# A change to a kernel

A Trainium2 kernel in raw Bass. Each change is traced through the code before it is run; then its result is given, and at the end why.

## The inputs

From the reference program:

~~~python
D_MODEL = 1024
BATCH = 1
SEQ = 256
DEPTH = 2
HEAD_DIM = 64
N_SB_HEADS = 12
SB_WIDTH = N_SB_HEADS * HEAD_DIM
N_MEM_HEADS = 4
MEM_WIDTH = N_MEM_HEADS * HEAD_DIM
MEM_TOKENS = 256
MIX_WIDTH = SB_WIDTH + MEM_WIDTH
POOL_WINDOWS = (2, 4, 8, 16)
N_POOL_GROUPS = len(POOL_WINDOWS)
POOL_WIDTH = SB_WIDTH
POOL_GROUP = POOL_WIDTH // N_POOL_GROUPS
D_FF = -(-8 * D_MODEL // (3 * 256)) * 256
SB_BLOCK = 128
N_A_LAYERS = DEPTH // 2
N_B_LAYERS = DEPTH - N_A_LAYERS
EPS = 1e-6
DEPTH_2 = 1
N_HEADS_A = 8
N_IDX_HEADS = 8
IDX_DIM = 32
TOPK_TOKENS = 256
N_HEADS_B = 8
N_KV_GROUPS_B = 2
HEADS_PER_GROUP = N_HEADS_B // N_KV_GROUPS_B
CMP_BLOCK = 32
CMP_STRIDE = 16
CMP_HIDDEN = 128
SLC_BLOCK = 64
N_SLC_BLOCKS = 16
WINDOW = 512
FORCED_SCORE = 1.0e4
N_BUCKETS = 32
MAX_DISTANCE = 128
D_FF_2 = 4 * D_MODEL
Q_BLOCK_A = 128
Q_BLOCK_B = 64
W_QA = N_HEADS_A * HEAD_DIM
W_KA = HEAD_DIM
W_VA = HEAD_DIM
W_QI = N_IDX_HEADS * IDX_DIM
W_KI = IDX_DIM
W_WI = N_IDX_HEADS
def setup_inputs(seed=0):
    out = dict(first_inputs(seed))
    for name, value in second_inputs(seed + 1).items():
        if name != "x":
            out[name + "_2"] = value
    return out
def setup_inputs(seed=0):
    import zlib
    import numpy as np
    out = dict(_drawn_inputs(seed))
    spreads = {}
    factors = {'mem_norm': 8.0,
     'kv_norm': 2.841,
     'b_norm_mix': 4.897,
     'norm_mix_2': 3.283,
     'cmp_pe_k_2': 8.0,
     'cmp_pe_v_2': 3.078,
     'norm_mlp_2': 3.141,
     'norm_final_2': 2.727}
    for name, (base, spread) in spreads.items():
        noise = np.random.default_rng([zlib.crc32(name.encode()), seed]).standard_normal(out[name].shape)
        drawn = base * np.exp(spread * noise) if base else spread * noise
        out[name] = __import__('jax').numpy.asarray(drawn.astype(out[name].dtype))
    for name, factor in factors.items():
        out[name] = (out[name] * factor).astype(out[name].dtype)
    return out
~~~

## The kernel

This version passes the check below. Parts that the changes do not touch are left out, as marked.

~~~python
import math
from contextlib import ExitStack
import numpy as np
import concourse.bass as bass
from concourse import mybir
S = 256
D = 1024
P = 128
KC = D // P
FF1 = 2816
FF2 = 4096
SB = 768
HD = 64
UNIT = 2048
# ... lines 15 to 23 left out
JOBS = [("in", 4, 2, "act"), ("mem_a", 2, 1, "act"), ("mem_b", 2, 1, "act"), ("a_out", 4, 2, "dve"),
# ... lines 25 to 28 left out
        ("branch_a", 2, 2, "dve"), ("out2", 4, 2, "dve"), ("up2", 16, 8, "dve"), ("down2", 16, 2, "dve")]
U0, G0, EMPTIED_BY, PAIR = {}, {}, [], []
_u = 0
for _n, _c, _g, _e in JOBS:
    U0[_n], G0[_n] = _u, len(EMPTIED_BY)
    _u += _c
    EMPTIED_BY += [_e] * _g
# ... lines 36 to 46 stand in the diff
          "norm_mlp_2", "final_norm"]
GCOL = {n: 8 * i for i, n in enumerate(GAMMAS)}
NGROW = 8 * len(GAMMAS) + SB // P
NORMS = ["a_mix", "mem", "a_ffn", "b_mix", "b_ffn", "final1", "mix2", "mlp2", "final2"]
NORM = {n: i for i, n in enumerate(NORMS)}
SET = {n: i for i, n in enumerate(["a_mix", "mem", "a_ffn", "b_mix", "b_ffn", "mix2", "branches", "mlp2"])}
HALF = {n: i for i, n in enumerate(["in", "a_out", "a_down", "q", "b_out", "b_down", "branch_a", "out2", "down2"])}
A0 = {"mem_a": 0, "mem_b": 4, "nsa": 8, "dsa": 24}
O0 = {"mem_a": 0, "sb": 2, "mem_b": 8, "nsa": 10, "dsa": 14}
def build(nc, A):
# ... lines 57 to 59 left out
    with ctx:
        def sem(name):
            return ctx.enter_context(nc.semaphore(name))
        first = (nc.sbuf_base + 511) // 512 * 512
        plan = {"at": 0}
        def place(name, cols, dt=fp32, at=None):
# ... lines 66 to 72 left out
        x_sb = place("x_sb", 2 * D)
        a_both = place("a_both", 2 * KC * S, f32r)
        a_hi, a_lo = a_both[:, 0:KC * S], a_both[:, KC * S:2 * KC * S]
        m_hi = place("m_hi", KC * S, f32r)
        m_lo = place("m_lo", KC * S, f32r)
        ident = place("ident", P)
# ... lines 79 to 82 left out
        h_hi = place("h_hi", 32 * S, f32r)
        h_lo = place("h_lo", 32 * S, f32r)
        r2 = plan["at"]
        xn = place("xn", 2 * D)
        kvm = place("kvm", 2 * 2 * 512)
# ... lines 88 to 98 left out
        mlp_a = place("mlp_a", 2 * 1024, at=r2)
        mlp_b = place("mlp_b", 2 * 1024, at=work_b)
# ... lines 101 to 140 left out
        s_hi, s_lo, s_mm = sem("hi_split"), sem("lo_split"), sem("unit_multiplied")
        s_gact, s_gdve = sem("groups_emptied_act"), sem("groups_emptied_dve")
# ... lines 143 to 146 left out
        s_ssq, s_rst, s_half, s_sig = sem("squares_summed"), sem("rms_inverted"), sem("half_multiplied"), sem("gates_ready")
# ... lines 148 to 150 left out
        s_gfin, s_tin, s_sbc = sem("final_gamma_loaded"), sem("table_inputs_loaded"), sem("sb_consts_loaded")
# ... lines 152 to 160 left out
        s_sg, s_hb, s_ht, s_hhi, s_hlo = (sem(n) for n in ("gate_act", "hidden", "hidden_transposed",
# ... lines 162 to 172 left out
        s_idr = sem("identity_rounded")
        s_fin, s_fin1, s_fin2 = sem("final_rows"), sem("last_rows_dve"), sem("last_rows_act")
        s_mean, s_root = sem("first_sums_added"), sem("root_taken")
        s_dup = sem("keys_copied")
# ... lines 177 to 184 stand in the diff
        def last_sum(T, n):
            at = (2 * n + T, 210)[n == 2]
            return tiny[:, at:at + 1]
        def tok(t, cols, T):
            return t[:, T * cols:(T + 1) * cols]
# ... lines 190 to 193 left out
        def bank(b, lo=0, hi=512):
            return ps[:, b, lo:hi]
        def both(t, cols, lo, n=512):
            return t[:, 0:2 * cols].rearrange("p (t n) -> p t n", t=2)[:, :, lo:lo + n]
        def pair_banks(q, lo=0, hi=512):
            return ps[:, 2 * q:2 * q + 2, lo:hi]
        def quad_banks(k, lo=0, hi=512):
            return ps[:, 4 * k:4 * k + 4, lo:hi]
        def slot(t, k, lo=0, hi=1024):
            return t[:, 1024 * k + lo:1024 * k + hi]
        def slices(t):
            return t.rearrange("p (s n) -> p s n", n=S)
        def ring(t, u):
            return t[:, (u % NRAW) * UNIT:(u % NRAW + 1) * UNIT]
        sb_tri, sb_ones = sbc[:, 0:P], sbc[:, P:2 * P]
# ... lines 209 to 214 stand in the diff
        nmax = [tiny[:, 16 + 2 * n:18 + 2 * n] for n in range(2)]
        rsum = [tiny[:, 20 + 2 * n:22 + 2 * n] for n in range(2)]
        rrec = [tiny[:, 24 + 2 * n:26 + 2 * n] for n in range(2)]
        cmx, csum, crec = (tiny[:, 32 + 16 * n:48 + 16 * n] for n in range(3))
# ... lines 219 to 245 left out
        def mem_probs(stage, h, lo=0, hi=512):
            return memP[stage][:, 512 * h + lo:512 * h + hi]
        def mem_probsT(h, lo=0, hi=512):
            return (pb, pt)[h // 2][:, 512 * (h % 2) + lo:512 * (h % 2) + hi]
        def sb_half(t, p, e, lo=0, hi=384):
# ... lines 251 to 256 left out
        def _(sp):
# ... lines 258 to 261 left out
            def in_half(nb, sem_):
                sp.dma_start(raw[:, 0:UNIT].rearrange("p (k n) -> p k n", k=2)[:, :, 512 * nb:512 * nb + 512],
                             A["in"][0:P, :].rearrange("p (k n) -> p k n", k=2)[:, :, 512 * nb:512 * nb + 512])\
                    .then_inc(sem_, 16)
# ... lines 266 to 312 left out
            for T in range(2):
                sp.wait_ge(s_fin1, T + 1)
                sp.wait_ge(s_fin2, T + 1)
                sp.dma_start(A["out"][T * P:(T + 1) * P, :], tok(xn, D, T)).then_inc(s_out, 16)
            sp.wait_ge(s_out, 32)
        @block.gpsimd
        def _(pool):
            nc.gpsimd.memset(ident[:, :], 1.0).then_inc(s_idn, 1)
# ... lines 321 to 327 left out
            pool.wait_ge(s_tin, 16)
            for n, (lo, hi) in enumerate(BUCKETS):
                nc.gpsimd.tensor_copy(stage[0:16, TABLE_J0 + lo:TABLE_J0 + hi],
                                      relT[0:16, n:n + 1].broadcast_to([16, hi - lo])).then_inc(s_tab, 1)
# ... lines 332 to 337 stand in the diff
            pool.dma_start(strip[:, :].rearrange("p (h c) -> p h c", h=16),
                           bass.AP(A["table"].tensor, 0, [[1, P], [512, 16], [1, 384]])).then_inc(s_strip, 16)
            pool.dma_start(caus[:, :], A["causal"]).then_inc(s_strip, 16)
            for n, kv in enumerate(("k", "v")):
# ... lines 342 to 344 left out
            def copied(dst, src, step, n):
                s_, d_ = both(front, W_FRONT, src, 1), both(dup, 768, dst, P)
# ... lines 347 to 349 left out
            pool.wait_ge(s_gact, emptied(G0["front"] + 1, "act"))
            copied(X_KC, C_KC + HD, -HD, HD)
            copied(X_VC, C_VC + HD, -HD, HD)
            pool.wait_ge(s_gact, emptied(G0["front"] + 2, "act"))
# ... lines 354 to 356 left out
            pool.wait_ge(s_gact, emptied(G0["front_rest"], "act"))
# ... lines 358 to 368 left out
            pool.wait_ge(s_hlo, 29)
            pool.dma_start(gfin[:, :], A["norm_final_2"].partition_broadcast(P)).then_inc(s_gfin, 16)
        @block.scalar
        def _(act):
# ... lines 373 to 379 left out
            def split_hi(us, i=0, n=UNIT):
                act.wait_ge(s_raw[us % NRAW], 16 * (us // NRAW + 1) + 16 * i)
                if not (isinstance(i, int) and us + 4 * i < NRAW):
                    act.wait_ge(s_mm, 4 * i + us - NRAW + 1)
                A_(ring(w_hi, us)[:, 0:n], ring(raw, us)[:, 0:n], ACT.Copy).then_inc(s_hi, 1)
# ... lines 385 to 393 left out
            def transposed_hi(k, dsts, banks):
                for r in banks:
                    act.wait_ge(s_tp, 4 * k + r + 1)
                    for j in range(2):
                        for g, hi in dsts:
                            c = 2 * r + j
                            src = bank(4 + r, S * j, S * j + S)
                            if g is None:
                                ins = A_(ch(hi, c), src, ACT.Copy)
# ... lines 403 to 409 stand in the diff
                transposed_hi(SET[set_], dsts, (0, 1))
                if rows_first:
                    split_hi(U0[following] + 1)
# ... lines 413 to 421 stand in the diff
                    ins = A_(mem_probs(stage, h, S * T, S * T + S), bank(MEM_L[h // 2] + h % 2, S * T, S * T + S), ACT.Exp,
                             bias=m_max[h][:, T:T + 1], accum_out=m_sum[h][:, T:T + 1])
                ins.then_inc(s_e, 1)
            def mem_copy(stage, p):
                act.wait_ge(s_pt, A0[stage] + 2 * p + 1)
                A_(mem_probsT(2 * p), bank(MEM_L[p]), ACT.Copy).then_inc(s_ptc, 1)
            def mem_hi(stage, p):
                pair_hi((O0[stage] + p, 6 + p), s_pv, A0[stage] + 2 * p + 2, a_hi if stage == "mem_a" else m_hi)
            def pair_hi(end, sem_, val, into=m_hi):
                o, c = end
                act.wait_ge(sem_, val)
                A_(ch(into, c), bank(out_bank(o), 0, S), ACT.Copy).then_inc(s_ohi, 1)
            act.wait_ge(s_gamT, 1)
            A_(gam[:, 0:NGROW], bank(0, 0, NGROW), ACT.Copy).then_inc(s_gam, 1)
# ... lines 436 to 442 left out
            def empty_group(g, view, norm, func=ACT.Copy, hi=512):
                act.wait_ge(s_rst, NORM["mix2" if norm == "front" else norm] + 1)
# ... lines 445 to 449 left out
            def part_hi(n, us=0):
# ... lines 451 to 455 left out
                A_(w_hi[:, v], raw[:, v], ACT.Copy).then_inc(s_hi if n == 3 else s_inh, 1)
# ... lines 457 to 475 left out
            A_(ident_r[:, :], ident[:, :], ACT.Copy).then_inc(s_idr, 1)
# ... lines 477 to 483 left out
            act.wait_ge(s_rst, 1)
# ... lines 485 to 489 left out
            for r in range(4):
                act.wait_ge(s_pool, r + 1)
                A_(poolT[0:96, 512 * r:512 * r + 512], ps[0:96, 4 + r, :], ACT.Copy).then_inc(s_poolc, 1)
            def grouped_hi(c):
                act.wait_ge(s_grp, c + 1)
                g = 8 * len(GAMMAS) + c
                A_(ch(a_hi, c), bank(c % 2, 0, S), ACT.Copy, scale=gam[:, g:g + 1]).then_inc(s_ghi, 1)
            def q_copy(k, dst, b, scale):
                act.wait_ge(s_qk, k + 1)
                A_(dst, bank(b), ACT.Copy, scale=scale).then_inc(s_qkc, 1)
# ... lines 500 to 513 left out
            mem_copy("mem_a", 1)
            grouped_hi(5)
            mem_hi("mem_a", 0)
            act.wait_ge(s_mm, U0["mem_b"] + 2)
# ... lines 518 to 557 stand in the diff
            for j in range(2, 10):
                split_hi(U0["a_down"] + j)
            split_hi(U0["a_down"] + 10)
            enter_norm("b_mix", "a_down", "b_mix", [(GCOL["kv_norm"], a_hi)], "kv")
            def query_rows_hi():
                for c in range(KC):
                    if c % 2 == 0:
                        act.wait_ge(s_nlo, 4 * SET["b_mix"] + c // 2 + 1)
                    g = GCOL["b_norm_mix"] + c
# ... lines 567 to 589 left out
            A_(sb_neg_r[:, :].rearrange("p (z n) -> p z n", z=2), sb_neg, ACT.Copy).then_inc(s_neg, 1)
# ... lines 591 to 630 left out
            split_hi(U0["b_out"] + 2)
            sb_hi(5)
            mem_copy("mem_b", 0)
            mem_exps("mem_b", 2)
            mem_exps("mem_b", 3)
            mem_copy("mem_b", 1)
# ... lines 637 to 643 stand in the diff
            enter_norm("final1", "b_down", "mix2", [(GCOL["norm_mix_2"], a_hi)], "front")
            split_hi(U0["front"] + 3)
            act.wait_ge(s_fin, 1)
            squares("mix2", x_sb, 0)
            squares("mix2", x_sb, 1)
            split_hi(U0["front"] + 4)
            act.preload_act_table(ACT.Exp)
            def front_block(job, b, done, col, n=512):
                act.wait_ge(s_mm, done)
# ... lines 653 to 658 left out
            def cmp_copy(n):
                act.wait_ge(s_mm, U0[("cmp_k", "cmp_v")[n]] + 1)
                A_(acc[:, 256 * n:256 * n + 256], ps[0:60, 7, 256 * n:256 * n + 256], ACT.Copy).then_inc(s_acc, 1)
            def x2_hi(n):
                act.wait_ge(s_x2p, n + 1)
                A_(x2(n, 0), x2_tokens(n), ACT.Copy).then_inc(s_x2h, 1)
# ... lines 665 to 670 left out
            A_(peT, bank(4, 0, 32), ACT.Copy).then_inc(s_pec, 1)
# ... lines 672 to 687 left out
            act.wait_ge(s_gact, emptied(G0["front_rest"], "act"))
# ... lines 689 to 693 left out
            A_(gth, ga2, ACT.Exp, scale=-2.0).then_inc(s_tanh, 1)
# ... lines 695 to 701 left out
            A_(vcmp, bank(7, 128, 256), ACT.Copy).then_inc(s_cmpc, 1)
# ... lines 703 to 713 left out
            for p in range(n + 3):
                if 2 <= p < n + 2:
                    act.wait_ge(s_pv, a0 + 2 * p - 6)
                    for e in range(2):
                        act.wait_ge(s_pt, a0 + 2 * p - 3 + e)
                        A_(probT_of(p - 2, e), bank(TB + e, 0, 384), ACT.Copy).then_inc(s_ptc, 1)
# ... lines 720 to 730 left out
                if p == 1:
                    q_copy(17, ch(TT, 2, 2), 7, HD ** -0.5)
                    act.wait_ge(s_cpt, 1)
                    A_(pct[:, :], bank(6), ACT.Copy).then_inc(s_cptc, 1)
# ... lines 735 to 740 left out
            act.wait_ge(s_gact, emptied(G0["gates"] + 3, "act"))
            for n in (1, 0):
                v = both(gates, 2 * D, D * n, D)
                A_(v, v, ACT.Sigmoid).then_inc(s_sig, 1)
            presplit("branch_a")
            split_hi(U0["out2"])
            transposed_hi(SET["branches"], [(None, a_hi)], (0, 1))
            split_hi(U0["out2"] + 1)
            transposed_hi(SET["branches"], [(None, a_hi)], (2, 3))
            rest("out2", 4)
            enter_norm("mlp2", "out2", "mlp2", [(GCOL["norm_mlp_2"], a_hi)], "up2")
            def up2(bs, i, qs=(0, 1)):
                b_of = bs + 2 * i
# ... lines 754 to 760 stand in the diff
            up2(1, 0, (1,))
            with act.Fori(0, 2) as i:
                up2(2, i)
                up2(3, i)
            up2(6, 0)
            up2(7, 0)
            rest("down2", 16)
            act.preload_act_table(ACT.Sqrt)
            def last_squares(T):
# ... lines 770 to 773 left out
                act.wait_ge(s_ssq, NORM["final2"] + 2 * T + n + 1)
                act.wait_ge(s_mean, T + 1)
                A_(t1[:, T:T + 1], last_sum(T, n), ACT.Sqrt, bias=var[:, T:T + 1]).then_inc(s_root, 1)
            def last_rows(T):
                act.wait_ge(s_rst, NORM["final2"] + T + 1)
                act.wait_ge(s_xg, 2 * T + len(LAST_COLUMNS[T]))
                v = tok(xn, D, T)[:, 640:1024]
                A_(v, v, ACT.Copy, scale=rst["final2"][:, T:T + 1]).then_inc(s_fin2, 1)
# ... lines 782 to 786 left out
        def _(dve):
# ... lines 788 to 793 left out
            def split_lo(us, i=0, n=UNIT):
                dve.wait_ge(s_hi, us + 1 + 4 * i)
                V.tensor_tensor(ring(w_lo, us)[:, 0:n], ring(raw, us)[:, 0:n],
                                ring(w_hi, us)[:, 0:n].bitcast(fp32), ALU.subtract).then_inc(s_lo, 1)
# ... lines 798 to 803 left out
            def inverse_rms(name, tile=None):
                at = slice(0, 2) if tile is None else slice(tile, tile + 1)
                y, v, g, e = rst[name][:, at], var[:, at], t1[:, at], t2[:, at]
                dve.wait_ge(s_ssq, NORM[name] + 1 + (tile or 0))
                link(V.scalar_tensor_tensor(v, ssq[:, 0:2][:, at], EPS, ssq[:, 2:4][:, at], ALU.add, ALU.add))
                link(V.tensor_scalar(y.bitcast(i32), v.bitcast(i32), -0.5, float(0x5F3759DF), ALU.mult, ALU.add))
                link(V.scalar_tensor_tensor(g, v, -0.5, y, ALU.mult, ALU.mult))
                for step in range(3):
                    link(V.tensor_tensor(e, g, y, ALU.mult))
                    ins = V.scalar_tensor_tensor(y, e, 1.5, y, ALU.add, ALU.mult)
                    if step < 2:
                        ins.then_inc(s_dve, 1)
                        chain[0] += 1
                        link(V.scalar_tensor_tensor(g, e, 1.5, g, ALU.add, ALU.mult))
                return ins
            def transposed_lo(k, dsts, banks):
                for r in banks:
                    dve.wait_ge(s_nhi, 4 * k + r + 1)
                    for j in range(2):
                        for g, hi, lo in dsts:
                            c = 2 * r + j
                            src, h = bank(4 + r, S * j, S * j + S), ch(hi, c).bitcast(fp32)
                            if g is None:
                                ins = V.tensor_tensor(ch(lo, c), src, h, ALU.subtract)
                            else:
                                ins = V.scalar_tensor_tensor(ch(lo, c), src, gam[:, g + c:g + c + 1], h,
                                                             ALU.mult, ALU.subtract)
                    ins.then_inc(s_nlo, 1)
            def half_done(name, nb, units):
                if nb == 0:
                    dve.wait_ge(s_half, HALF[name] + 1)
                else:
# ... lines 836 to 841 stand in the diff
                if sum_first:
                    add_to_x(prev, units, 0)
                split_lo(U0[following])
                if not sum_first:
                    add_to_x(prev, units, 0)
                transposed_lo(SET[set_], dsts, (0,))
                if following in QUADS:
                    transposed_lo(SET[set_], dsts, (1,))
                    add_to_x(prev, units, 1)
                else:
                    add_to_x(prev, units, 1)
# ... lines 853 to 860 stand in the diff
                V.tensor_tensor(ch(lo, c), bank(out_bank(o), 0, S), ch(hi, c).bitcast(fp32),
                                ALU.subtract).then_inc(s_olo, 1)
            def marked(ins):
                chain[0] += 1
# ... lines 865 to 886 left out
            V.tensor_tensor(stack, ident[0:60, 0:30], ident[0:60, 30:60], ALU.add).then_inc(s_stk, 1)
# ... lines 888 to 908 left out
            inverse_rms("a_mix").then_inc(s_rst, 1)
# ... lines 910 to 915 left out
            inverse_rms("mem").then_inc(s_rst, 1)
            presplit("mem_b")
            presplit("a_out")
            def grouped_lo(c):
                dve.wait_ge(s_ghi, c + 1)
                g = 8 * len(GAMMAS) + c
                V.scalar_tensor_tensor(ch(a_lo, c), bank(c % 2, 0, S), gam[:, g:g + 1], ch(a_hi, c).bitcast(fp32),
                                       ALU.mult, ALU.subtract).then_inc(s_glo, 1)
# ... lines 924 to 937 left out
            mem_copy("mem_a", 1)
            grouped_lo(5)
            mem_lo("mem_a", 0)
# ... lines 941 to 980 stand in the diff
            rest("a_down", 11)
            enter_norm("b_mix", "a_down", 11, "b_mix", [(GCOL["kv_norm"], a_hi, a_lo)], "kv")
            split_lo(U0["kv"] + 3)
            for c in range(KC):
                if c % 2 == 0:
                    dve.wait_ge(s_qnh, c // 2 + 1)
                g = GCOL["b_norm_mix"] + c
                ins = V.scalar_tensor_tensor(ch(m_lo, c), bank(4 + c // 2, S * (c % 2), S * (c % 2) + S), gam[:, g:g + 1],
                                             ch(m_hi, c).bitcast(fp32), ALU.mult, ALU.subtract)
# ... lines 990 to 996 left out
            def q_copy(k, dst, b):
                dve.wait_ge(s_qk, k + 1)
                V.tensor_scalar(dst, bank(b), HD ** -0.5, None, ALU.mult).then_inc(s_qkd, 1)
# ... lines 1000 to 1006 left out
            def sb_plus(p, heads=(0, 1)):
                for e in heads:
# ... lines 1009 to 1011 left out
                    V.scalar_tensor_tensor(sb_half(sbL, p, e), bank(SB_BANK[p % 3] + e, 0, 384), 0.0,
                                           sb_half(sbE, p, e), ALU.max, ALU.add).then_inc(s_sbl, 1)
# ... lines 1014 to 1049 left out
            def final_rows(name, dst, load_no, sem_):
# ... lines 1051 to 1057 left out
            dve.wait_ge(s_rst, NORM["final1"] + 1)
# ... lines 1059 to 1062 left out
            V.tensor_tensor(rst["front"], rst["mix2"], rst["final1"], ALU.mult).then_inc(s_rst, 1)
# ... lines 1064 to 1066 left out
            def x2_assemble(n):
                dve.wait_ge(s_x2t, n + 1)
                for par in range(2):
                    for g in range(2):
# ... lines 1071 to 1075 left out
                        dst = pb[64 * par:64 * par + 64, 480 * n:480 * n + 480]\
# ... lines 1077 to 1079 left out
            def x2_lo(n):
                dve.wait_ge(s_x2h, n + 1)
                V.tensor_tensor(x2(n, 1), x2_tokens(n), x2(n, 0).bitcast(fp32), ALU.subtract).then_inc(s_x2, 1)
# ... lines 1083 to 1089 left out
            dve.wait_ge(s_gact, emptied(G0["front"] + 2, "act"))
# ... lines 1091 to 1165 left out
            V.tensor_tensor(pc_v, pc_v, per_row(cmx), ALU.subtract).then_inc(s_clm, 1)
# ... lines 1167 to 1227 left out
            for nb in range(2):
                v = gv[:, :, D + 512 * nb:D + 512 * nb + 512]
                V.tensor_tensor(v, v, pair_banks(PAIR[G0["branch_b"] + nb]), ALU.mult).then_inc(s_gdve, 1)
            split_lo(U0["out2"])
            dve.wait_ge(s_sig, 2)
            for nb in range(2):
# ... lines 1234 to 1236 left out
                V.tensor_tensor(va, va, pair_banks(PAIR[G0["branch_a"] + nb]), ALU.mult).then_inc(s_gdve, 1)
                dve.wait_ge(s_gdve, emptied(G0["branch_a"] + nb, "dve"))
                V.tensor_tensor(va, va, vb, ALU.add).then_inc(s_mx, 1)
                if nb:
                    split_lo(U0["out2"] + 1)
                transposed_lo(SET["branches"], [(None, a_hi, a_lo)], (2 * nb, 2 * nb + 1))
            rest("out2", 4)
            enter_norm("mlp2", "out2", 4, "mlp2", [(GCOL["norm_mlp_2"], a_hi, a_lo)], "up2")
            dve.wait_ge(s_rst, NORM["mlp2"] + 1)
            link(V.tensor_tensor(rms2, rst["mlp2"], rst["mlp2"], ALU.mult))
            def up2(bs, i, qs=(0, 1)):
# ... lines 1248 to 1254 stand in the diff
                V.tensor_tensor(slices(t), quad_banks(bs % 2, 0, S), slices(slot(mlp_b, bs % 2)), ALU.add).then_inc(s_gdve, 1)
                dve.wait_ge(s_gdve, emptied(G0["up2"] - 1, "dve") + b_of + 1)
                V.scalar_tensor_tensor(t, t, 0.0, t, ALU.max, ALU.mult).then_inc(s_gh, 1)
                dve.wait_ge(s_hhi, 22 + b_of + 1)
                cols = bass.ds(1024 * bs + 2048 * i, 1024)
                V.tensor_tensor(h_lo[:, cols], t, h_hi[:, cols].bitcast(fp32), ALU.subtract).then_inc(s_hlo, 1)
            up2(0, 0, (1, 2))
            up2(1, 0, (1,))
# ... lines 1263 to 1269 left out
            def last_add(T, n):
# ... lines 1271 to 1278 left out
                V.scalar_tensor_tensor(v, src, rms2[:, T:T + 1], v, ALU.mult, ALU.add).then_inc(s_xadd, 1)
            def last_gamma(T, n):
                dve.wait_ge(s_xadd, 2 * T + n + 1)
                cols = slice(*LAST_COLUMNS[T][n])
                V.tensor_tensor(tok(xn, D, T)[:, cols], tok(x_sb, D, T)[:, cols], gfin[:, cols], ALU.mult)\
                    .then_inc(s_xg, 1)
            def last_mean(T):
                n = len(LAST_COLUMNS[T]) - 1
                dve.wait_ge(s_ssq, NORM["final2"] + 2 * T + n)
# ... lines 1288 to 1290 left out
                else:
                    V.tensor_scalar(var[:, 0:1], last_sum(0, 0), EPS, None, ALU.add).then_inc(s_mean, 1)
            def last_rows(T):
# ... lines 1294 to 1297 left out
                dve.wait_ge(s_ssq, NORM["final2"] + 2 * T + n + 1)
# ... lines 1299 to 1303 left out
                V.tensor_tensor(y, e, g, ALU.mult).then_inc(s_rst, 1)
                dve.wait_ge(s_rst, NORM["final2"] + T + 1)
# ... lines 1306 to 1316 left out
        def _(pe):
            MM = nc.tensor.matmul
            def group_free(g):
                for q in PAIRS[g]:
                    pair_free(g, q)
            def pair_free(g, q):
                before = [h for h in range(g) if q in PAIRS[h]]
                if before:
                    e = EMPTIED_BY[before[-1]]
                    pe.wait_ge(s_gact if e == "act" else s_gdve, emptied(before[-1], e))
# ... lines 1327 to 1340 left out
            def block_unit(us, i, q, g, parts, wd=512, nk=4, before=None, need=None):
                pe.wait_ge(s_lo, us + 1 + 4 * i)
                mult_pieces(us, [(nk * q + k, 2 * PAIR[g], wd, wd * k) for k in range(nk)], parts, 0, KC - 1,
                            before, need).then_inc(s_mm, 1)
            def wide_job(name, n, parts, c0=0, before=None, need=None, tail=None, inside=None, between=None,
# ... lines 1346 to 1360 left out
                def right_free(also):
                    def call():
                        group_free(g + 1)
                        if also:
                            also()
                    return call
                def part_ready(n, also):
                    def call():
                        pe.wait_ge(*((s_lo, 1) if n == 3 else (s_ino, n + 1)))
                        if also:
                            also()
# ... lines 1372 to 1393 left out
                if by_tile:
                    for j in (n - 2, n - 1):
                        pe.wait_ge(s_lo, U0[name] + j + 1)
                    for T in range(2):
                        for i, (lo, hi) in enumerate(LAST_COLUMNS[T]):
                            for j in (n - 2, n - 1):
                                for k in range(2):
                                    c = c0 + 2 * j + k
                                    cols = slice(D * k + lo, D * k + hi)
# ... lines 1403 to 1420 left out
            def block_job(name, n, parts, before=None, need=None):
                for b in range(n):
                    group_free(G0[name] + b)
                    for q in range(2):
                        block_unit(U0[name] + 2 * b + q, 0, q, G0[name] + b, parts,
                                   before=before if b + q == 0 else None, need=need if b == 0 else None)
            def normed(set_):
                seen = set()
                def need(c):
                    if c // 2 not in seen:
                        seen.add(c // 2)
                        pe.wait_ge(s_nlo, 4 * SET[set_] + c // 2 + 1)
                return need
# ... lines 1434 to 1441 left out
            def x_flips(prev, nb):
                def call():
                    pe.wait_ge(s_gdve, emptied(G0[prev] + nb, "dve"))
                    flips(lambda T: tok(x_sb, D, T), (2 * nb, 2 * nb + 1))
                return call
            MH, AH, HH = (m_hi, m_lo), (a_hi, a_lo), (h_hi, h_lo)
# ... lines 1448 to 1454 left out
            nc.tensor.transpose(bank(0, 0, NGROW), gamrow[0:NGROW, :], ident[0:NGROW, 0:NGROW]).then_inc(s_gamT, 1)
# ... lines 1456 to 1464 left out
            def in_piece(j, nb, k):
                return mult_pieces(U0["in"] + j, [(2 * j + k, 2 * PAIR[G0["in"] + nb], 512, D * k + 512 * nb)], AH, 0, KC - 1,
                                   need=in_need)
            def first_piece(us, n):
                c, b = 2 * us + n % 2, 2 * PAIR[G0["in"] + n // 2]
                cols = slice(FIRST_PARTS[n], FIRST_PARTS[n] + 512)
# ... lines 1471 to 1506 left out
            pe.wait_ge(s_gact, emptied(G0["in"] + 1, "act"))
# ... lines 1508 to 1585 left out
            pe.wait_ge(s_gact, emptied(G0["mem_a"], "act"))
# ... lines 1587 to 1612 left out
            wide_job("a_out", 4, AH, need=mixed_a, inside=x_flips("a_out", 0))
            both_parts = a_both[:, :].rearrange("p (z c n) -> p z c n", z=2, n=S)
            def slices_piece(us, i, c, k, which):
                cols = [slice(512 * (c % 4) + P * s, 512 * (c % 4) + P * s + P) for s in range(4)]
# ... lines 1617 to 1629 left out
            def first_block(name, set_, prev, turned=None):
                need, us, g = normed(set_), U0[name], G0[name]
                left = PAIR[G0[prev]]
                halves = [(2 * q, 2 * q + 1) for q in (left, 1 - left)]
                pair_free(g, left)
                pe.wait_ge(s_lo, us + 1)
                for c in range(4):
                    if c == 3:
                        x_flips(prev, 1)()
                    need(c)
                    slices_piece(us, 0, c, 0, halves[0])
                pair_free(g, 1 - left)
                for c in range(4):
                    ins = slices_piece(us, 0, c, 0, halves[1])
                ins.then_inc(s_mm, 1)
                pe.wait_ge(s_lo, us + 2)
                for c in range(4, 8):
                    need(c)
                    if c == 6 and turned:
                        turned()
                    ins = slices_piece(us + 1, 0, c, 0, range(4))
                ins.then_inc(s_mm, 1)
            def blocks_loop(name, bs, i):
                b_of = bs + 2 * i
                if isinstance(b_of, int):
                    group_free(G0[name] + bs)
# ... lines 1656 to 1701 stand in the diff
            def b_round(r, after):
                def call():
                    pe.wait_ge(s_gact, after)
                    if r < 4:
                        pe.wait_ge(s_qnl, r + 1)
                    t, c0 = B_ROUNDS[r]
                    two_chunks(ROUND_BANK[r], lambda c, T: srcs[t](c0 + c, T))
                return call
# ... lines 1710 to 1714 left out
            wide_job("q", 4, MH, need=lambda c: pe.wait_ge(s_qnl, c // 2 + 1), before={0: {1: b_round(0, keys_in), 3: b_round(1, keys_in)},
# ... lines 1716 to 1771 left out
            def out_piece(c):
# ... lines 1773 to 1775 left out
                if c % 2 == 0:
                    pe.wait_ge(s_lo, U0["b_out"] + c // 2 + 1)
# ... lines 1778 to 1807 left out
            out_columns(1, 1).then_inc(s_mm, 1)
            pe.wait_ge(s_lo, U0["b_out"] + 4)
            pe.wait_ge(s_olo, O0["nsa"])
            out_columns(3, 0).then_inc(s_half, 1)
# ... lines 1812 to 1819 stand in the diff
                                              src[:, cols * T + src_col:cols * T + src_col + P], ident[:, :])
                return ins
            def cmp_flips():
                pe.wait_ge(s_gact, emptied(G0["front"] + 1, "act"))
                pe.wait_ge(s_ind, 64)
                nc.tensor.transpose(bank(4, 0, 32), per, ident[0:32, 0:32]).then_inc(s_peT, 1)
# ... lines 1826 to 1867 left out
            def index_inputs():
                pe.wait_ge(s_gact, emptied(G0["front"] + 2, "act"))
# ... lines 1870 to 1923 left out
            for b in range(3):
                group_free(G0["front"] + b)
                for q in range(2):
                    block_unit(U0["front"] + 2 * b + q, 0, q, G0["front"] + b, AH,
                               before={(0, 0): {2: x_flips("b_down", 1)}, (2, 0): {2: cmp_flips, 3: cmp_flips_exchanged}}.get((b, q)),
                               need=normed("mix2") if b == 0 else None)
# ... lines 1930 to 2002 left out
            pe.wait_ge(s_gact, emptied(G0["front_a"], "act"))
# ... lines 2004 to 2031 left out
            def mix_flips(nb):
                def call():
                    pe.wait_ge(s_mx, nb + 1)
                    flips(lambda T: tok(gates, 2 * D, T), (2 * nb, 2 * nb + 1))
# ... lines 2036 to 2055 left out
            wide_job("down2", 16, HH, need=lambda c: pe.wait_ge(s_hlo, 22 + c // 4 + 1), by_tile=True)
# ... lines 2057 to 2062 left out
FIRST_PARTS = (0, 1024, 512, 1536)
# ... lines 2064 to 2069 left out
LAST_COLUMNS = (((0, 512), (512, 1024)), ((0, 512), (512, 768), (768, 1024)))
# ... lines 2071 to 2169 left out
~~~

## The check

Each version is built for the chip and then run in the instruction-level simulator with its race detector on. The run must end, and the outputs must be finite and agree with the reference within bounds. A version can fail by a data race, a semaphore race, a deadlock, NaN or inf, wrong values, a read of memory that it has not written, or a refusal by the build. The simulator fills memory that was never written with NaN and refuses most reads of bytes that still belong to an earlier tile. The race detector takes semaphore waits and drains, with what follows from them, as order. Queue order serves between TensorE's matmuls and transposes, except in the row-tile case below; on another engine it does not order a compute instruction's write after an earlier compute instruction's read, whatever the distance. It also counts as data races, when nothing orders them, two engines on one PSUM bank and 32-partition quadrant, reads included; two matmuls from different row tiles of one tiling mode into one bank and quadrant; and two Pool instructions in which different Q7 cores both read or both write the same 16 partitions, the cores being counted from each operand's start partition. A wait on an engine's compute instruction covers its earlier compute instructions. Most reads of SBUF or PSUM bytes last written under another tensor's name are refused, padding included.

## Change 1, to the kernel above

~~~diff
--- before.py
+++ after.py
@@ -36,11 +36,14 @@
     for _k in range(_g):
         PAIR.append(0 if _n == "gates" or not PAIR else (2, 0)[_k] if _n == "branch_b" else 1 - PAIR[-1])
 PAIRS = [(q,) for q in PAIR]
-QUADS = ("up2",)
+QUADS = ("a_gu", "b_gu", "up2")
 for _n, _c, _g, _e in JOBS:
     for _k in range(_g):
         if _n in QUADS:
             PAIRS[G0[_n] + _k] = ((0, 1), (2, 3))[_k % 2]
+        if _n in ("a_down", "b_down"):
+            PAIR[G0[_n] + _k] = 2 + _k
+            PAIRS[G0[_n] + _k] = (2 + _k,)
 def emptied(g, engine):
     return EMPTIED_BY[:g + 1].count(engine)
 GAMMAS = ["mem_norm", "a_norm_mix", "a_norm_ffn", "kv_norm", "b_norm_mix", "b_norm_ffn", "norm_mix_2",
@@ -177,8 +180,8 @@
         s_idn = sem("identity_built")
         s_last, s_xadd, s_xg = sem("last_products"), sem("last_added"), sem("last_times_gamma")
         s_ind = sem("cmp_inputs_loaded")
-        s_gm = sem("gated_product")
-        s_gh, s_cor = sem("hidden_squared"), sem("corrections_copied")
+        s_gm, s_up = sem("gate_normed"), sem("gate_times_up")
+        s_gh, s_rT, s_rb, s_cor = (sem(n) for n in ("hidden_squared", "rms_turned", "rms_rows_ready", "corrections_copied"))
         s_stk, s_acc, s_hid = sem("stack_ready"), sem("cmp_products_copied"), sem("cmp_hidden")
         s_wi, s_gbe, s_cau = sem("index_weights"), sem("head_gate_exps"), sem("index_masked")
         s_peT, s_pec, s_x2t = sem("embeddings_transposed"), sem("embeddings_copied"), sem("cmp_tokens_transposed")
@@ -209,6 +212,7 @@
         sb_neg = sbc[:, 512:1024].rearrange("p (z n) -> p z n", z=2)[:, :, P:2 * P]
         ssq, var, t1, t2 = tiny[:, 0:4], tiny[:, 4:6], tiny[:, 6:8], tiny[:, 208:210]
         rst = {n: tiny[:, 160 + 2 * i:162 + 2 * i] for i, n in enumerate(NORMS + ["front"])}
+        rms_rows = kvm[:, 0:S]
         rms2 = tiny[:, 212:214]
         memP = {"mem_a": memPA, "mem_b": memPB}
         m_max, m_sum, m_rec = ([tiny[:, 184 + 8 * k + 2 * h:186 + 8 * k + 2 * h] for h in range(4)] for k in range(3))
@@ -332,6 +336,7 @@
             pool.wait_ge(s_tab, 1 + len(BUCKETS))
             pool.dma_start(A["table"], stage[0:16, 0:512]).then_inc(s_tabd, 16)
             pool.wait_ge(s_mm, U0["b_down"] + 1)
+            pool.wait_ge(s_hlo, 22)
             pool.dma_start(gfin[:, :], A["final_norm"].partition_broadcast(P)).then_inc(s_gfin, 16)
             pool.wait_ge(s_mm, U0["b_down"] + 11)
             pool.wait_ge(s_tabd, 16)
@@ -403,7 +408,7 @@
                             else:
                                 ins = A_(ch(hi, c), src, ACT.Copy, scale=gam[:, g + c:g + c + 1])
                     ins.then_inc(s_nhi, 1)
-            def enter_norm(norm, prev, set_, dsts, following, rows_first=False):
+            def enter_norm(norm, prev, set_, dsts, following, rows_first=False, squares_first=False):
                 split_hi(U0[following])
                 if not rows_first:
                     split_hi(U0[following] + 1)
@@ -413,9 +418,12 @@
                 act.wait_ge(s_gdve, emptied(G0[prev], "dve"))
                 squares(norm, x_sb, 0)
                 transposed_hi(SET[set_], dsts, (2, 3))
-                split_hi(U0[following] + 2)
+                if not squares_first:
+                    split_hi(U0[following] + 2)
                 act.wait_ge(s_gdve, emptied(G0[prev] + 1, "dve"))
                 squares(norm, x_sb, 1)
+                if squares_first:
+                    split_hi(U0[following] + 2)
             def mem_exps(stage, h):
                 act.wait_ge(s_m, A0[stage] + h + 1)
                 for T in range(2):
@@ -518,40 +526,37 @@
             empty_group(G0["mem_b"], both(kvm[:, 1024:2048], 512, 0), "mem")
             mem_hi("mem_a", 1)
             rest("a_out", 4)
+            def rms_rows_copy(n):
+                act.wait_ge(s_rT, n)
+                A_(rms_rows, bank(4, 0, S), ACT.Copy).then_inc(s_rb, 1)
             def corrections(job, counted, bs, b_of):
                 if not isinstance(b_of, int) or b_of >= 2:
                     act.wait_ge(s_gdve, emptied(G0[job] - 1, "dve") + b_of - 1)
                 A_(slices(slot(mlp_b, bs % 2)), quad_banks(bs % 2, S, 2 * S), ACT.Copy).then_inc(s_cor, 1)
             def gated_act(name, done, norm):
-                def body(bs, i, last=False, final=False, entry=False):
+                def body(bs, i, final=False, entry=False):
                     b_of = bs + 2 * i
-                    if not last:
-                        for q in range(1 if entry else 0, 1 if final else 2):
-                            split_hi(U0[name] + 2 * bs + 2 + q, i)
-                        if entry:
-                            act.wait_ge(s_rst, NORM[norm] + 1)
-                        act.wait_ge(s_mm, U0[name] + 2 * bs + 2 + 4 * i)
-                        if not isinstance(b_of, int) or b_of >= 2:
-                            act.wait_ge(s_gdve, emptied(G0[name] - 1, "dve") + b_of - 1)
-                        for T in range(2):
-                            g0 = 1024 * (bs % 2) + 256 * T
-                            ins = A_(mlp_a[:, g0:g0 + 256], bank(2 * PAIR[G0[name] + bs] + T, 0, 256), ACT.Sigmoid,
-                                     scale=rst[norm][:, T:T + 1])
-                        ins.then_inc(s_sg, 1)
-                        if final:
-                            split_hi(U0[name] + 2 * bs + 3)
-                    if last or not isinstance(b_of, int) or b_of >= 1:
-                        b = bs - 1
-                        act.wait_ge(s_ht, done + b + 1 + 2 * i)
-                        A_(h_hi[:, bass.ds(512 * b + 1024 * i, 512)], bank(4 + b % 2), ACT.Copy).then_inc(s_hhi, 1)
+                    if entry:
+                        rms_rows_copy(done // 11 + 1)
+                    for q in range(1 if entry else 0, 1 if final else 2):
+                        split_hi(U0[name] + 2 * bs + 2 + q, i)
+                    act.wait_ge(s_mm, U0[name] + 2 * bs + 2 + 4 * i)
+                    if not isinstance(b_of, int) or b_of >= 2:
+                        act.wait_ge(s_hb, done + b_of - 1)
+                    corrections(name, done, bs, b_of)
+                    act.wait_ge(s_gm, done + b_of + 1)
+                    A_(slot(mlp_b, bs % 2, 0, 512), slot(mlp_a, bs % 2, 0, 512), ACT.Sigmoid).then_inc(s_sg, 1)
+                    if final:
+                        split_hi(U0[name] + 2 * bs + 3)
+                    act.wait_ge(s_hb, done + b_of + 1)
+                    A_(h_hi[:, bass.ds(512 * bs + 1024 * i, 512)], slot(mlp_a, bs % 2, 512, 1024), ACT.Copy).then_inc(s_hhi, 1)
                 body(0, 0, entry=True)
                 with act.Fori(0, 4) as i:
                     body(1, i)
                     body(2, i)
                 body(9, 0)
                 body(10, 0, final=True)
-                body(11, 0, last=True)
-            enter_norm("a_ffn", "a_out", "a_ffn", [(GCOL["a_norm_ffn"], a_hi)], "a_gu")
+            enter_norm("a_ffn", "a_out", "a_ffn", [(GCOL["a_norm_ffn"], a_hi)], "a_gu", squares_first=True)
             act.wait_ge(s_tabd, 16)
             act.preload_act_table(ACT.Sigmoid)
             gated_act("a_gu", 0, "a_ffn")
@@ -637,7 +642,7 @@
             mem_hi("mem_b", 0)
             split_hi(U0["b_out"] + 3)
             mem_hi("mem_b", 1)
-            enter_norm("b_ffn", "b_out", "b_ffn", [(GCOL["b_norm_ffn"], a_hi)], "b_gu", rows_first=True)
+            enter_norm("b_ffn", "b_out", "b_ffn", [(GCOL["b_norm_ffn"], a_hi)], "b_gu", rows_first=True, squares_first=True)
             act.preload_act_table(ACT.Sigmoid)
             gated_act("b_gu", 11, "b_ffn")
             rest("b_down", 11)
@@ -754,7 +759,7 @@
                 for q in qs:
                     split_hi(U0["up2"] + 2 * bs + 2 + q, i)
                 act.wait_ge(s_mm, U0["up2"] + 2 * bs + 2 + 4 * i)
-                corrections("up2", 0, bs, b_of)
+                corrections("up2", 22, bs, b_of)
                 act.wait_ge(s_gh, b_of + 1)
                 A_(h_hi[:, bass.ds(1024 * bs + 2048 * i, 1024)], slot(mlp_a, bs % 2), ACT.Copy).then_inc(s_hhi, 1)
             up2(0, 0, (1, 2))
@@ -836,6 +841,13 @@
                     dve.wait_ge(s_mm, U0[name] + units)
             def add_to_x(name, units, nb):
                 half_done(name, nb, units)
+                if name in ("a_down", "b_down"):
+                    for T in range(2):
+                        v = tok(x_sb, D, T)[:, 512 * nb:512 * nb + 512]
+                        ins = V.scalar_tensor_tensor(v, bank(2 * PAIR[G0[name] + nb] + T), rst[name[0] + "_ffn"][:, T:T + 1], v,
+                                                     ALU.mult, ALU.add)
+                    ins.then_inc(s_gdve, 1)
+                    return
                 v = x_sb[:, :].rearrange("p (t n) -> p t n", t=2)[:, :, 512 * nb:512 * nb + 512]
                 V.tensor_tensor(v, v, pair_banks(PAIR[G0[name] + nb]), ALU.add).then_inc(s_gdve, 1)
             def enter_norm(norm, prev, units, set_, dsts, following, sum_first=False):
@@ -853,8 +865,11 @@
                     transposed_lo(SET[set_], dsts, (1,))
                 split_lo(U0[following] + 1)
                 transposed_lo(SET[set_], dsts, (2, 3))
+                if following in ("a_gu", "b_gu"):
+                    inverse_rms(norm).then_inc(s_rst, 1)
                 split_lo(U0[following] + 2)
-                inverse_rms(norm).then_inc(s_rst, 1)
+                if following not in ("a_gu", "b_gu"):
+                    inverse_rms(norm).then_inc(s_rst, 1)
             def pair_lo(end, hi=m_hi, lo=m_lo):
                 o, c = end
                 dve.wait_ge(s_ohi, o + 1)
@@ -941,40 +956,35 @@
             mem_lo("mem_a", 1)
             rest("a_out", 4)
             def gated_dve(name, done, norm):
-                def body(bs, i, last=False, final=False, entry=False):
+                def body(bs, i, entry=False):
                     b_of = bs + 2 * i
-                    if not last:
-                        for q in range(1 if entry else 0, 1 if final else 2):
-                            split_lo(U0[name] + 2 * bs + 2 + q, i)
-                        dve.wait_ge(s_sg, done + b_of + 1)
-                        q = PAIR[G0[name] + bs]
-                        g, h = (t[:, 1024 * (bs % 2):1024 * (bs % 2) + 512] for t in (mlp_a, mlp_b))
-                        def times(dst, lo, sem_):
-                            for T in range(2):
-                                ins = V.scalar_tensor_tensor(dst[:, 256 * T:256 * T + 256], bank(2 * q + T, lo, lo + 256),
-                                                             rst[norm][:, T:T + 1], g[:, 256 * T:256 * T + 256],
-                                                             ALU.mult, ALU.mult)
-                            ins.then_inc(sem_, 1)
-                        times(g, 0, s_gm)
-                        dve.wait_ge(s_gm, done + b_of + 1)
-                        if not isinstance(b_of, int) or b_of >= 2:
-                            dve.wait_ge(s_ht, done + b_of - 1)
-                        times(h, 256, s_gdve)
-                        if final:
-                            split_lo(U0[name] + 2 * bs + 3)
-                    if last or not isinstance(b_of, int) or b_of >= 1:
-                        b = bs - 1
-                        dve.wait_ge(s_hhi, done + b + 1 + 2 * i)
-                        cols = bass.ds(512 * b + 1024 * i, 512)
-                        V.tensor_tensor(h_lo[:, cols], bank(4 + b % 2), h_hi[:, cols].bitcast(fp32), ALU.subtract)\
-                            .then_inc(s_hlo, 1)
+                    if not entry:
+                        split_lo(U0[name] + 2 * bs + 2, i)
+                    c_, t = slot(mlp_b, bs % 2), slot(mlp_a, bs % 2)
+                    g, h = t[:, 0:512], t[:, 512:1024]
+                    if entry:
+                        dve.wait_ge(s_rb, done // 11 + 1)
+                    dve.wait_ge(s_cor, done + b_of + 1)
+                    if not isinstance(b_of, int) or b_of >= 2:
+                        dve.wait_ge(s_hhi, done + b_of - 1)
+                    V.tensor_tensor(slices(t), quad_banks(bs % 2, 0, S), slices(c_), ALU.add).then_inc(s_gdve, 1)
+                    dve.wait_ge(s_gdve, emptied(G0[name] - 1, "dve") + b_of + 1)
+                    V.tensor_tensor(slices(g), slices(g), rms_rows.unsqueeze(1).broadcast_to([P, 2, S]), ALU.mult).then_inc(s_gm, 1)
+                    dve.wait_ge(s_gm, done + b_of + 1)
+                    V.tensor_tensor(h, h, g, ALU.mult).then_inc(s_up, 1)
+                    dve.wait_ge(s_up, done + b_of + 1)
+                    dve.wait_ge(s_sg, done + b_of + 1)
+                    V.tensor_tensor(h, h, c_[:, 0:512], ALU.mult).then_inc(s_hb, 1)
+                    split_lo(U0[name] + 2 * bs + 3, i)
+                    dve.wait_ge(s_hhi, done + b_of + 1)
+                    cols = bass.ds(512 * bs + 1024 * i, 512)
+                    V.tensor_tensor(h_lo[:, cols], h, h_hi[:, cols].bitcast(fp32), ALU.subtract).then_inc(s_hlo, 1)
                 body(0, 0, entry=True)
                 with dve.Fori(0, 4) as i:
                     body(1, i)
                     body(2, i)
                 body(9, 0)
-                body(10, 0, final=True)
-                body(11, 0, last=True)
+                body(10, 0)
             enter_norm("a_ffn", "a_out", 4, "a_ffn", [(GCOL["a_norm_ffn"], a_hi, a_lo)], "a_gu")
             dve.wait_ge(s_tabd, 16)
             gated_dve("a_gu", 0, "a_ffn")
@@ -1248,7 +1258,7 @@
                 b_of = bs + 2 * i
                 for q in qs:
                     split_lo(U0["up2"] + 2 * bs + 2 + q, i)
-                dve.wait_ge(s_cor, 0 + b_of + 1)
+                dve.wait_ge(s_cor, 22 + b_of + 1)
                 if not isinstance(b_of, int) or b_of >= 2:
                     dve.wait_ge(s_hhi, 22 + b_of - 1)
                 t = slot(mlp_a, bs % 2)
@@ -1656,46 +1666,26 @@
                 else:
                     pe.wait_ge(s_gdve, emptied(G0[name] - 1, "dve") + b_of - 1)
                 slices_block(name, bs, i)
+            def rms_flips(norm):
+                def call():
+                    pe.wait_ge(s_rst, NORM[norm] + 1)
+                    for T in range(2):
+                        ins = nc.tensor.transpose(bank(4, P * T, P * T + P), rst[norm][:, T:T + 1].broadcast_to([P, P]),
+                                                  ident[:, :])
+                    ins.then_inc(s_rT, 1)
+                return call
             def gated_pe(name, done, set_, prev):
-                need = normed(set_)
-                def mult(bs, i):
-                    b_of = bs + 2 * i
-                    if isinstance(b_of, int):
-                        group_free(G0[name] + bs)
-                    else:
-                        pe.wait_ge(s_gdve, emptied(G0[name] - 1, "dve") + b_of - 1)
-                    start = isinstance(b_of, int) and bs == 0
-                    for q in range(2):
-                        block_unit(U0[name] + 2 * bs + q, i, q, G0[name] + bs, AH,
-                                   before={2: x_flips(prev, 1)} if start and q == 0 else None,
-                                   need=need if start else None)
-                def flip(bs, i, bound=False):
-                    b_of = bs + 2 * i
-                    pe.wait_ge(s_gdve, emptied(G0[name] - 1, "dve") + b_of + 1)
-                    if not isinstance(b_of, int) or b_of >= 2 or done:
-                        if not (isinstance(b_of, int) and done + b_of < 2):
-                            pe.wait_ge(s_hlo, done + b_of - 1)
-                    h = mlp_b[:, 1024 * (bs % 2):1024 * (bs % 2) + 512]
-                    for c in range(2):
-                        for T in range(2):
-                            ins = nc.tensor.transpose(bank(4 + bs % 2, S * c + P * T, S * c + P * T + P),
-                                                      h[:, 256 * T + P * c:256 * T + P * c + P], ident[:, :])
-                    ins.then_inc(s_ht, 1)
-                mult(0, 0)
-                mult(1, 0)
-                flip(0, 0)
+                first_block(name, set_, prev, rms_flips(set_))
+                pe.wait_ge(s_rb, done // 11 + 1)
+                blocks_loop(name, 1, 0)
                 with pe.Fori(0, 4) as i:
-                    mult(2, i)
-                    flip(1, i)
-                    mult(3, i)
-                    flip(2, i)
-                mult(10, 0)
-                flip(9, 0)
-                return lambda: flip(10, 0)
-            a_last_flip = gated_pe("a_gu", 0, "a_ffn", "a_out")
+                    blocks_loop(name, 2, i)
+                    blocks_loop(name, 3, i)
+                blocks_loop(name, 10, 0)
+            gated_pe("a_gu", 0, "a_ffn", "a_out")
             def hidden(done):
                 return lambda c: pe.wait_ge(s_hlo, done + c // 2 + 1)
-            wide_job("a_down", 11, HH, need=hidden(0), between=a_last_flip, inside=x_flips("a_down", 0))
+            wide_job("a_down", 11, HH, need=hidden(0), inside=x_flips("a_down", 0))
             block_job("kv", 3, AH, before={2: x_flips("a_down", 1)}, need=normed("b_mix"))
             srcs = {"q": lambda c, T: tok(qB, D, T)[:, P * c:P * c + P],
                     "k": lambda c, T: tok(kvB, 2 * SB, T)[:, P * c:P * c + P], "m": mem_keys(1)}
@@ -1812,8 +1802,8 @@
             out_columns(2, 1).then_inc(s_mm, 1)
             out_columns(3, 1, (0,), x_flips("b_out", 0))
             out_columns(3, 1, (1,)).then_inc(s_mm, 1)
-            b_last_flip = gated_pe("b_gu", 11, "b_ffn", "b_out")
-            wide_job("b_down", 11, HH, need=hidden(11), between=b_last_flip, inside=x_flips("b_down", 0))
+            gated_pe("b_gu", 11, "b_ffn", "b_out")
+            wide_job("b_down", 11, HH, need=hidden(11), inside=x_flips("b_down", 0))
             def flip128(b, col, src, cols, src_col):
                 for T in range(2):
                     ins = nc.tensor.transpose(bank(b, col + P * T, col + P * T + P),
~~~

### Trace

1. Hunks in order.
- QUADS gains a_gu and b_gu, on quads (0,1)/(2,3). a_down and b_down move to pairs 2 and 3, banks 4-7.
- Semaphores s_up, s_rT and s_rb are new, and s_gm is renamed. `rms_rows` is kvm[:, 0:256].
- Pool's gfin load gains `s_hlo, 22`.
- ACT's enter_norm may run squares before `split_hi(+2)`.
- The ACT body becomes corrections, sigmoid into mlp_b, and a copy to h_hi. s_cor is offset by 22 in up2.
- add_to_x scales by rst for the down jobs. DVE's inverse_rms moves ahead of `split_lo(+2)` for the gated jobs.
- The DVE body is rewritten in place on mlp_a.
- PE uses first_block, rms_flips and blocks_loop. The hidden flips and `between` go.

2. Arithmetic. A group holds 256 gate and 256 up columns, as the old reads `bank(.., 0, 256)` and `times(h, 256, ..)` show. Slices 0 and 1 are gate, slices 2 and 3 are up. So `t[:, 0:512]` is gate and `t[:, 512:1024]` is up, features on partitions and 256 tokens each. h_hi at 512*bs is then chunks 2bs and 2bs+1, as `hidden` with c // 2 expects. Gate gets rms before the sigmoid and in the product. Up lacks it, but rms is per token and the down product is linear, and add_to_x multiplies by `rst[name[0] + "_ffn"]` per token row. The values agree.

3. The rms row. `transpose(bank(4, P*T..), rst[:, T:T+1].broadcast_to([P, P]), ident)` gives out[p, j] = rst[j], fp32 in and out, 256 columns in one bank. Is bank 4 still being read? The call sits at c == 6 after `need(6)`, a wait on s_nlo 4*SET+4, so all four lo passes are finished, and each followed its hi pass. Bank 4 is free. ACT then copies it after s_rT 1 (second layer 2), and PE waits s_rb before block 1 writes banks 4-7. The same s_nlo wait frees banks 5-7.

4. Deadlock on entry? PE at unit us+1 waits s_rst. DVE reaches inverse_rms after add 1, `split_lo(+1)` and transposed_lo (2,3). It needs s_ssq, from squares(.,1) on ACT, which follows transposed_hi (2,3). Those need the flips of half 1, issued at c == 3 of the first unit after s_gdve. DVE's add 1 comes after transposed_lo (0) and (1) because a_gu is in QUADS, and PE's need(2) requires only row 1. No cycle. `split_hi(+2)` now stands behind squares on ACT and DVE's `split_lo(+2)` behind inverse_rms, neither needed before the flip.

5. Unit counts. s_raw index and the 4*i step fix the ring at period four. Body 0: ACT splits +3, having split +2 on entry; DVE splits +3 at its end. Body b: ACT splits 2b+2 and 2b+3; DVE splits 2b+2 first and 2b+3 after s_hb. ACT's split of 2b+3 needs s_mm 2b, already reached when body b-1 waited for 2(b-1)+2. PE block b needs lo parts 2b and 2b+1, both made in DVE body b-1 from block 2 on. Middle trip i=2, bs=1, b=5: units 12 and 13, correct. Body 10: ACT splits 22, then 23 after the sigmoid and before the s_hb wait; DVE splits 22, then 23. No missing and no double unit, and s_hlo ends at 11 and 22.

6. Slots in mlp_a. DVE's add for b overwrites slot b%2. ACT's reads of b-2 (sigmoid, h_hi copy) are covered by `s_hhi, done + b_of - 1`. DVE's own h_lo read of b-2 is on a queue whose order does not serve write after read. Body b-1 waited for its own s_gdve increment, an instruction behind that read, so the read is complete.

7. Slots in mlp_b. ACT's corrections for b overwrite slot b%2, last read by DVE's add (s_gdve b-1) and by `h * c_` (s_hb done+b-1). Both are waited for. The sigmoid over c_[0:512] waits s_gm, behind the add that read c_. DVE's product waits s_up and s_sg. The g and h updates in place each carry their waits.

8. First writes. ACT's corrections at b=0 are now mlp_b's first writer. Earlier readers of that region: PE is covered by s_mm, DVE by the chain s_rst to s_rT, and ACT itself by s_ssq inside that chain. DVE's first write of mlp_a follows s_cor. The h_hi overwrite in the second layer follows s_mm, hence all a_down matmuls, since matmuls complete in order.

9. rms_rows on kvm[:, 0:256]. mlp_a spans exactly xn's 2048 columns, so no overlap with kvm. mem_b lives in kvm[:, 1024:2048]; mem_a's lower part has been consumed by PE before s_rT. The copy writes all 256 columns under the name kvm before DVE reads them, after s_rb. Overlays of kvm are left out, so nothing is claimed of them.

10. PSUM. ACT reads columns S:2S and DVE 0:S of the same banks: DVE waits s_cor, so they never meet. The Trainium skill's PSUM page makes any two engines on one bank and quadrant an error, and here PE returns to a quad only after s_gdve b-1, past both reads. a_down on pair 2 waits for group 9's emptying, and group 10 sits on pair (0,1). Does x_flips of half 0 into banks 4 and 5 hit the a_down result? It waits for emptied(G0), the add that read them; half 1 likewise for banks 6 and 7. kv and front keep PAIR values in 0/1, last used by group 10, and group_free finds that.

11. add_to_x reads one PSUM operand, with rst as pointer scalar and x_sb in place; legal. rst was written long before, with several DVE self-waits between. Its increment on the second instruction covers the first.

12. s_cor: 11+11, then up2 waits 22+b+1, consistent. The s_gh counts are untouched. Removed s_ht waits: the printed users are all gone. The gfin wait s_hlo 22 covers the last reads of mlp_a, mlp_b and rms_rows. Other loads in left-out lines cannot be judged.

13. Weighing. No printed line yields a fault. The riskiest new access is PE's rms transpose into bank 4 and block 1's overwrite of it, closed by `need(6)` and by `pe.wait_ge(s_rb, done // 11 + 1)`. Residual risk lies in unseen overlays and loads. The forecast is a pass.

Verdict before the run: it passes the check (chance of passing: 80 in 100).

### Result

The version passed the check. It also gave the right result on a Trainium2 chip.

## Why change 1 passed

A near version failed with a data race:

~~~text
RaceCondition: Single-core race (core 0)
WRITE(gfin_75) without proper synchronization with prior op READ(mlp_b_74) which is DVE instruction #391, but this WRITE is only synchronized with DVE instructions through #387. The current op is SDMA packets on SWDGE queue 0 (qPoolDynamic) engines 0,1,2,3,4,5,6,7,8,9,10,11,12,13,14,15 (#2 on engine 0).
Prior Instruction I-2514 : DVE TensorTensor wait:S[gate_act]>=22 out=[dt.float32@mlp_a_73_set+512:[[2048, 128], [1, 512]]] in=[dt.float32@mlp_a_73_set+512:[[2048, 128], [1, 512]], dt.float32@mlp_b_74_set:[[2048, 128], [1, 512]]] op=AluOpType.mult  update:S[hidden]++1
[cut]
~~~

From that version to this one:

~~~diff
--- before.py
+++ after.py
@@ -337,4 +337,5 @@
             pool.dma_start(A["table"], stage[0:16, 0:512]).then_inc(s_tabd, 16)
             pool.wait_ge(s_mm, U0["b_down"] + 1)
+            pool.wait_ge(s_hlo, 22)
             pool.dma_start(gfin[:, :], A["final_norm"].partition_broadcast(P)).then_inc(s_gfin, 16)
             pool.wait_ge(s_mm, U0["b_down"] + 11)
~~~

The place most easily broken is Pool's load of `final_norm` into `gfin`. The message shows that these bytes overlap `mlp_b`; the placement of `gfin` and the value of `work_b`, where `mlp_b` is placed, are left out. After the change DVE's product `V.tensor_tensor(h, h, c_[:, 0:512], ALU.mult)` reads `mlp_b`. For block 10 of the second layer it waits for s_sg 11+10+1 = 22, the message's `S[gate_act]>=22`, with `update:S[hidden]++1`.

Without the added line, Pool waits for `s_mm, U0["b_down"] + 1`. That first unit needs its lo part, made by the `split_lo` opening DVE's body 10, and s_hlo 12 for chunks 0 and 1. The `split_lo`, the add, the rms product, the up product and the blamed product are consecutive. So DVE #387 is likely that `split_lo` and #391 the product, four later.

`pool.wait_ge(s_hlo, 22)` is met only by block 10's `h_lo` subtraction, which follows the product on DVE. The check's rule, that a wait on an engine's compute instruction covers its earlier compute instructions, decides the case. In the kernel before the change, `mlp_b` was last read by PE's `flip(10, 0)`, passed as `between=b_last_flip`. That flip likely preceded the first unit's increment; its position is left out.

The trace in hindsight. The forecast was right. Step 12 decided it: "The gfin wait s_hlo 22 covers the last reads of mlp_a, mlp_b and rms_rows", which recounts as 11+11 increments, the last behind block 10's product. It did not show that the wait was needed, and step 13 ranked the rms transpose in bank 4 as riskier. No step that bears on the result proved false. Step 5 is loose where it says that DVE's body 0 splits +3 "at its end", since the `h_lo` subtraction follows that split. It takes the ring period from the `s_raw` wait's `16 * i` and the `4 * i` step, since NRAW is left out. Step 8 rests on left-out reader lines and an unseen `squares`, and step 9 on left-out overlays of kvm and on where mem_a's keys were read. The pass settles these doubts, and those about other loads, for the checker; the separate chip run gave the right result.

To carry over. When a change makes a later instruction the last reader of a scratch buffer, check each DMA that reloads overlapping bytes: the waits or drains ahead of it must prove that last read complete, as a wait on the increment of a compute instruction at or behind that last read on its engine does, and a wait on a consumer's first unit that did not itself wait for that read does not.
